# A change to a kernel

A Trainium2 kernel in raw Bass. Each change is traced through the code before it is run; then its result is given, and at the end why.

## The inputs

From the reference program:

~~~python
D_MODEL = 2048
BATCH = 1
SEQ = 256
DEPTH = 1
DEC_BATCH = 8
DEC_SEQ = 8
PAST_LEN = 2048
PAGE_SIZE = 128
LRU_WIDTH = D_MODEL // 2
LRU_BLOCKS = 16
LRU_BLOCK = LRU_WIDTH // LRU_BLOCKS
LRU_C = 8.0
CONV_WIDTH = 4
DN_HEAD_DIM = 128
DN_HEADS = (D_MODEL // 2) // DN_HEAD_DIM
DN_DK = DN_HEAD_DIM
DN_DV = DN_HEAD_DIM
DN_QK = DN_HEADS * DN_DK
DN_VW = DN_HEADS * DN_DV
DN_CHUNK = 64
POOL_WIDTH = D_MODEL // 2
POOL_WINDOWS = (2, 4, 8, 16)
POOL_GROUPS = 4
POOL_GROUP = POOL_WIDTH // POOL_GROUPS
POOL_BUF = 15
D_FF = 4 * D_MODEL
EPS = 1e-6
IN_SPLITS = (LRU_WIDTH, LRU_WIDTH, DN_QK, DN_QK, DN_VW, DN_VW, DN_HEADS, DN_HEADS, POOL_WIDTH, D_MODEL, D_MODEL, D_MODEL)
D_IN = sum(IN_SPLITS)
kernel_name = 'hybrid_rglru_deltanet_pool_step'
~~~

The reference program's inputs, by name, type and shape:

~~~text
x_prompt: float32 [1, 256, 2048]
x_sample: float32 [8, 8, 2048]
state_lru_h: float32 [1, 8, 1024]
state_lru_conv: float32 [1, 8, 3, 1024]
state_dn_s: float32 [1, 8, 8, 128, 128]
state_dn_conv: float32 [1, 8, 3, 3072]
state_pool: float32 [1, 8, 15, 1024]
norm_mix: float32 [1, 2048]
w_in: float32 [1, 2048, 13328]
lru_conv_w: float32 [1, 4, 1024]
lru_conv_b: float32 [1, 1024]
lru_gate_a_w: float32 [1, 16, 64, 64]
lru_gate_a_b: float32 [1, 1024]
lru_gate_x_w: float32 [1, 16, 64, 64]
lru_gate_x_b: float32 [1, 1024]
lru_lambda: float32 [1, 1024]
dn_conv_w: float32 [1, 4, 3072]
dn_a_log: float32 [1, 8]
dn_dt_bias: float32 [1, 8]
dn_norm_w: float32 [1, 128]
pool_w: float32 [1, 4, 256, 256]
pool_scale: float32 [1, 1024]
w_br_lru: float32 [1, 1024, 2048]
w_br_dn: float32 [1, 1024, 2048]
w_br_pool: float32 [1, 1024, 2048]
w_out: float32 [1, 2048, 2048]
norm_mlp: float32 [1, 2048]
w_up: float32 [1, 2048, 8192]
w_down: float32 [1, 8192, 2048]
norm_final: float32 [2048]
~~~

## The kernel

This version passes the check below. Parts that the changes do not touch are left out, as marked.

~~~python
from contextlib import ExitStack
import numpy as np
import concourse.bass as bass
from concourse import mybir
ALU = mybir.AluOpType
ACT = mybir.ActivationFunctionType
F32 = mybir.dt.float32
F32R = mybir.dt.float32r
P = 128
D = 2048
NP, DB, DT = 256, 8, 8
NS = DB * DT
N = NP + NS
W = D // 2
FF = 4 * D
KD, KW = D // P, W // P
# ... lines 17 to 26 left out
CT = 32
C_MIX, C_MLP, C_FIN, C_CW = 0, KD, 2 * KD, 3 * KD
# ... lines 29 to 37 left out
LRU_N, LRU_T = QKV_N + 6 * 8, QKV_T + 6 * 4
GPL_N, GPL_T = LRU_N + 4 * 8, LRU_T + 4 * 4
POOL_N, POOL_T = GPL_N + 4 * 12, GPL_T + 4 * 8
GPP_N, GPP_T = POOL_N + 16, POOL_T + 8
# ... lines 42 to 45 left out
class Chain:
    def __init__(self, eng, sem):
        self.eng, self.sem, self.n, self.loop = eng, sem, 0, None
    def link(self, ins):
        ins.then_inc(self.sem, 1)
        self.n += 1
        if self.loop is None:
            self.eng.wait_ge(self.sem, self.n)
        else:
            it, start, first, per = self.loop
            self.eng.wait_ge(self.sem, it * per + (self.n - first * per))
# ... lines 57 to 59 left out
    def leave(self, times, name):
        _, start, _, per = self.loop
        assert self.n - start == per, (name, self.n - start)
        self.n, self.loop = start + times * per, None
def cols(t, index, width, lo=0, n=None, rows=P):
    n = width if n is None else n
    if isinstance(index, int):
        return t[0:rows, index * width + lo:index * width + lo + n]
    return t[0:rows, bass.ds(index * width + lo, n)]
def build(nc, A):
    with ExitStack() as ctx:
# ... lines 71 to 80 left out
        MG = sb("merged", KD * N)
# ... lines 82 to 90 left out
        PRM = sb("params", NPAR)
        R = sb("rms_scale", N)
        GS = sb("gate", 2 * N)
        RN, BG = sb("qk_scale_rows", N), sb("beta_gamma_rows", N)
        RS, SELS = sb("rows_split", 2 * N, F32R), sb("row_pickers", 2 * P, F32R)
        COL = sb("token_columns", 3 * 56)
# ... lines 97 to 109 left out
        def scr(lo, n, rows=P):
            return SCR[0:rows, lo:lo + n]
        CI, CO, PAD = scr(0, CT * 24), scr(768, CT * 27), [scr(1632, 347), scr(1984, 347)]
        CV, TR, TI, TH, G2, GL, AA = (scr(2336 + 2 * N * i, 2 * N) for i in range(7))
        GWT = scr(2336 + 14 * N, 4 * P)
# ... lines 115 to 120 stand in the diff
        VT, XX, YY = scr(2 * N, N), scr(3 * N, N), scr(4 * N, N)
        o = 5 * N + 64
        XT, KT, QT, KB, EG, COMB, DTM, LT, QKD = (
# ... lines 124 to 126 left out
        VB, KBG, KDC = scr(o, 3 * P), scr(o + 3 * P, 3 * P), scr(o + 6 * P, 3 * P)
# ... lines 128 to 145 left out
        AX = [ctx.enter_context(nc.psum_tensor(f"aux{i}", [P, 512], F32)) for i in range(4)]
# ... lines 147 to 156 left out
        prefix_ready, tail_copied, conv_ready, th_ready, qkv_ready = map(sem, (
# ... lines 158 to 161 left out
        (gw_loaded, gates_psum, gate_tanh, la_ready, a_ready, m_ready, root_ready, h_ready, lho_copied,
         gsq_ready, gin_ready, gth_ready) = map(sem, (
            "gw_loaded", "gates_psum", "gate_tanh", "log_a_ready", "a_ready", "one_minus_a2", "root_ready",
            "h_ready", "lho_copied", "gelu_sq", "gelu_in", "gelu_tanh"))
        of_ready, ohi_ready, o_ready = sem("of_ready"), sem("ohi_ready"), sem("o_ready")
# ... lines 167 to 185 left out
        out_stored, y_stored = sem("out_stored"), sem("y_stored")
# ... lines 187 to 189 left out
        def _(sp):
# ... lines 191 to 193 left out
            def load(n0, per, it, j, w, row, col):
# ... lines 195 to 198 left out
                rows = w[row:row + 512] if isinstance(row, int) else w[bass.ds(row, 512)]
# ... lines 200 to 202 left out
            def first(j):
# ... lines 204 to 210 left out
            def gated(it, n0, name):
                for s in range(2):
                    for j in range(4):
                        load(n0, 12, it, 6 * s + j, A["w_in"], j * 512, it * 512 + (G0[name] + s * 256))
                    for j in range(2):
                        load(n0, 12, it, 6 * s + 4 + j, A["w_back"], BACK[name] + j * 512, it * 512 + s * 256)
# ... lines 217 to 263 left out
        def _(pool):
            ch = Chain(pool, pool_step)
# ... lines 266 to 318 left out
            pool.dma_start(CI, A["conv_in"]).then_inc(conv_in_loaded, 16)
            pool.dma_start(GWT, A["gates"][:, 0:4 * P]).then_inc(gw_loaded, 16)
# ... lines 321 to 343 left out
            def history(strip, strips_done, ct, evac):
                if strips_done is not None:
                    pool.wait_ge(conv_ready, strips_done)
                    pool.wait_ge(tail_copied, strips_done)
                for m in range(2):
                    ins = pool.tensor_copy(
                        PAD[m][:, NP + 3:347].rearrange("p (b t) -> p b t", b=DB)[:, :, 0:CW - 1],
                        cols(CI, ct, 24, 24 * m, 24).rearrange("p (b t) -> p b t", b=DB))
                ins.then_inc(prefix_ready, 1)
                pool.wait_ge(evacuated, evac)
                for m in range(2):
                    pool.tensor_copy(cols(CO, ct, 27, 27 * m, 3), PAD[m][:, NP:NP + 3])
                    ins = pool.tensor_copy(
                        cols(CO, ct, 27, 27 * m + 3, 24).rearrange("p (b t) -> p b t", b=DB),
                        PAD[m][:, NP + 3:347].rearrange("p (b t) -> p b t", b=DB)[:, :, DT:DT + 3])
                ins.then_inc(tail_copied, 1)
            history(0, None, 0, 2 + BANKS)
            with pool.Fori(1, 12) as s:
# ... lines 362 to 367 stand in the diff
                    ins = pool.tensor_copy(cols(LHO, it, 18, 9 * m + 1, 8),
                                           TR[:, m * N + NP + DT - 1:(m + 1) * N:DT])
                ins.then_inc(lho_copied, 1)
            def gate_weights(it):
                pool.wait_ge(gates_psum, it)
                pool.dma_start(GWT, cols(A["gates"], it, 4 * P)).then_inc(gw_loaded, 16)
            lru(0)
# ... lines 375 to 393 stand in the diff
                pool.wait_ge(dt_exp, h + 1)
                pool.tensor_tensor(DTM, DTM, MASKI[:], ALU.mult).then_inc(dtm_ready, 1)
                pool.wait_ge(khat_ready, h + 1)
# ... lines 397 to 403 stand in the diff
                pool.dma_start(A["p_out"][h], S1).then_inc(ss_stored, 16)
                pool.wait_ge(ss_stored, h * 32 + 32)
            def clear_rows():
                for t in (XT, LT, XX, YY, QKD):
                    pool.memset(t[NS:P, NP:N], 0.0)
                for t in (VB, KBG, KDC):
# ... lines 410 to 422 stand in the diff
            ups = UP.rearrange("p (m c) -> p m c", m=2)
            ch.link(pool.memset(ups[:, :, 0:PB], 0.0))
            pool.wait_ge(pool_loaded, 32)
# ... lines 426 to 442 left out
                        samples[m][:, :, DT:DT + PB])
                ins.then_inc(ptail_copied, 1)
            pool.wait_ge(ptail_copied, GROUPS)
# ... lines 446 to 452 stand in the diff
                if s:
                    pool.wait_ge(zb_psum, s)
                for m in range(2):
# ... lines 456 to 458 left out
            pool.wait_ge(o_ready, 12)
            pool.dma_start(X2, A["x"]).then_inc(x2_loaded, 16)
# ... lines 461 to 470 left out
        def joined(a, b):
            return {i: [*a.get(i, ()), *b.get(i, ())] for i in {*a, *b}}
        def walk(split, n0, per, it, tiles, after):
            for j in range(tiles):
                split(n0, per, it, j)
                for step in after.get(j + 1, ()):
                    step()
        def walk_ahead(split, n0, per, it, tiles, after):
            split(n0, per, it, 0)
            for j in range(tiles):
                if j + 1 < tiles:
                    split(n0, per, it, j + 1)
                for step in after.get(j + 1, ()):
# ... lines 484 to 490 stand in the diff
                steps[4 * s - 1] = [lambda s=s: silu(s)]
            for i, part in enumerate((0, 1, 6, 2, 4, 5)):
                steps[10 + 4 * i] = [lambda part=part: rows(part)]
            return steps
# ... lines 495 to 510 stand in the diff
        @block.scalar
        def _(act):
            ch = Chain(act, act_step)
            act.dma_start(PRM[:], A["params"]).then_inc(const_loaded, 16)
            act.dma_start(LH0[:], A["lru_h0"]).then_inc(const_loaded, 16)
            def split(n0, per, it, j):
                n = n0 + it * per + j
# ... lines 518 to 520 left out
                act.activation(HI[:, slot * TILE:(slot + 1) * TILE], RAW[:, slot * TILE:(slot + 1) * TILE],
                               ACT.Copy).then_inc(hi_ready, 1)
            def root(n, rows=P):
# ... lines 524 to 528 left out
            for g in range(4):
# ... lines 530 to 532 left out
                for k in range(4 * g, 4 * g + 4):
                    if k % 2 == 0:
                        act.wait_ge(x_loaded[k // 2], 16)
                    act.activation(XH[:, k * N:(k + 1) * N], MG[:, k * N:(k + 1) * N], ACT.Copy,
                                   scale=PRM[:, C_MIX + k:C_MIX + k + 1]).then_inc(xhi_ready, 1)
                split(0, 8, 0, 2 * g + 1)
                for i in (2 * g, 2 * g + 1):
                    act.activation(QKV[:, 2 * i * N:2 * (i + 1) * N], MG[:, 2 * i * N:2 * (i + 1) * N],
                                   ACT.Square).then_inc(sqx_ready, 1)
            def silu(strip):
                act.wait_ge(conv_ready, strip + 1)
                act.activation(TH, CV, ACT.Tanh).then_inc(th_ready, 1)
            def row_scalars(part):
# ... lines 546 to 552 left out
                if part == 2:
                    act.wait_ge(row_e, 1)
                    act.activation(ROW[8], ROW[7], ACT.Exp, scale=-1.0).then_inc(row_f, 1)
# ... lines 556 to 570 left out
            steps = qkv_steps(lambda: root(1), silu, row_scalars)
# ... lines 572 to 580 left out
            def qk_squares(i):
# ... lines 582 to 584 left out
                for r in range(4 * i, 4 * i + 4):
                    if r >= 8:
                        act.wait_ge(sq_used, 1 + r - 7)
                    act.activation(SQ8[:, r % 8 * N:(r % 8 + 1) * N], QKV[:, r * N:(r + 1) * N],
                                   ACT.Square).then_inc(qk_sq, 1)
            def lru_step(it, k):
                if k == 0:
                    act.wait_ge(gates_psum, it + 1)
                    for m in range(2):
                        act.activation(TR[:, m * N:(m + 1) * N], AX[2 * m][:, 0:N], ACT.Tanh, scale=0.5,
                                       bias=cols(PRM, it, 2, C_GA + m, 1))
                        ins = act.activation(TI[:, m * N:(m + 1) * N], AX[2 * m + 1][:, 0:N], ACT.Tanh, scale=0.5,
                                             bias=cols(PRM, it, 2, C_GX + m, 1))
                    ins.then_inc(gate_tanh, 1)
                elif k == 1:
                    act.wait_ge(la_ready, it + 1)
                    ch.link(act.activation(AA, TR, ACT.Exp))
                    act.activation(TH, TR, ACT.Tanh)
                    act.activation(G2, AA, ACT.Square).then_inc(a_ready, 1)
                elif k == 2:
                    act.wait_ge(m_ready, it + 1)
# ... lines 606 to 616 stand in the diff
            def lru(it, after):
                walk_ahead(split, LRU_N, 8, it, 8, after)
            lru(0, {**{i + 1: [lambda i=i: qk_squares(i)] for i in range(3)},
                    4: [lambda: silu(11), lambda: qk_squares(3)],
                    6: [lambda: row_scalars(3)], 7: [lambda: root(2)]})
            for it in range(1, 4):
                lru(it, lru_steps(lru_step, it - 1))
            def gate(it, s, t0, g0):
                act.wait_ge(evacuated, it * 8 + (t0 + 4 * s + 2 + BANKS))
                act.activation(GS[:], GS[:], ACT.Tanh, scale=0.5).then_inc(gate_ready, 1)
            def dn_step(h, k):
                if k == 0:
                    act.wait_ge(bc_psum, h + 1)
                    act.wait_ge(dt_ready, h + 1)
                    act.activation(DTM, DTM, ACT.Exp).then_inc(dt_exp, 1)
                    act.activation(EG, AX[2][:, 0:N], ACT.Exp)
                    act.activation(VT, cols(QKV, h, N, V0), ACT.Copy).then_inc(vt_ready, 1)
                elif k == 1:
                    act.wait_ge(tok_psum, h + 1)
# ... lines 636 to 642 stand in the diff
                    ins.then_inc(tok_scaled, 1)
                elif k == 15:
                    act.wait_ge(uw_psum, h + 1)
                    act.activation(W0, AX[0][:, 0:P], ACT.Copy)
                    act.activation(U12[:, 0:P], AX[0][:, P:2 * P], ACT.Copy)
                    act.activation(U12[0:NS, P:2 * P], AX[0][0:NS, 2 * P:3 * P], ACT.Copy)
                    act.activation(COMB[:, P:N], AX[1][:, P:N], ACT.Copy, scale=-1.0).then_inc(w0_ready, 1)
# ... lines 650 to 671 stand in the diff
                act.wait_ge(dn_done, HEADS)
                act.activation(OSQ, QKV[:, V0:V0 + 8 * N], ACT.Square).then_inc(osq_ready, 1)
            def z_gate(s):
                act.wait_ge(evacuated, Z_T + 2 * s + 2 + BANKS)
                act.activation(ZT, GS[:], ACT.Tanh, scale=0.5).then_inc(zr_tanh, 1)
                act.wait_ge(of_ready, 8 + s + 1)
                act.activation(OH[:, 2 * s * N:2 * (s + 1) * N], O1, ACT.Copy).then_inc(ohi_ready, 1)
            walk(split, Z_N, 16, 0, 16, {**late(3, GPP_T, 4), 4: [o_squares], 6: [lambda: root(3)],
                                         8: [lambda: z_gate(0)], 12: [lambda: z_gate(1)], 16: [lambda: z_gate(2)]})
            def merged_hi(strip):
                act.wait_ge(merged_ready, strip + 1)
                act.activation(cols(MH, strip, 2 * N), cols(MG, strip, 2 * N), ACT.Copy, scale=0.5) \
                    .then_inc(mhi_ready, 1)
            def gated_dn(it, after):
# ... lines 686 to 692 left out
            def residual(s):
# ... lines 694 to 696 left out
                act.activation(GS[:], cols(X2, s, 2 * N), ACT.Square).then_inc(sq2_ready, 1)
                for m in range(2):
                    ins = act.activation(cols(XH, s, 2 * N, m * N, N), cols(X2, s, 2 * N, m * N, N), ACT.Copy,
                                         scale=cols(PRM, s, 2, C_MLP + m, 1))
# ... lines 701 to 706 left out
            def relu2(it, s):
# ... lines 708 to 711 left out
                act.activation(OH[:, 2 * s * N:2 * (s + 1) * N], HF, ACT.Copy).then_inc(hf_ready, 1)
# ... lines 713 to 715 left out
            def last_squares(d):
                act.wait_ge(evacuated, 7 * 24 + MLP_T + 8 + 2 * d + 2 + BANKS)
                act.wait_ge(sq2_used, 8 + d)
                act.activation(GS[:], X2[:, 2 * d * N:2 * (d + 1) * N], ACT.Square).then_inc(sq2_ready, 1)
                if d < 6:
                    for c in (2 * d, 2 * d + 1):
                        ins = act.activation(MG[:, c * N:(c + 1) * N], X2[:, c * N:(c + 1) * N], ACT.Copy,
                                             scale=PRM[:, C_FIN + c:C_FIN + c + 1])
# ... lines 724 to 739 left out
        def _(dve):
            ch = Chain(dve, dve_step)
            link = ch.link
            dve.sem_inc(lo_ready, RING)
            dve.sem_inc(evacuated, BANKS)
            def tt(out, a, b, op):
                return dve.tensor_tensor(out, a, b, op)
            def ts(out, a, s1, op0, s2=None, op1=None):
                return dve.tensor_scalar(out, a, s1, s2, op0, op1) if op1 is not None else \
                    dve.tensor_scalar(out, a, s1, None, op0)
            def stt(out, a, s, b, op0, op1):
                return dve.scalar_tensor_tensor(out=out, in0=a, scalar=s, in1=b, op0=op0, op1=op1)
            def split(n0, per, it, j):
                slot = (n0 + it * per + j) % RING
                dve.wait_ge(hi_ready, it * per + (n0 + j + 1))
                t = slice(slot * TILE, (slot + 1) * TILE)
                tt(LO[:, t], RAW[:, t], HI[:, t].bitcast(F32), ALU.subtract).then_inc(lo_ready, 1)
            def tile_done(n0, per, it, j):
                dve.wait_ge(tile_used, it * per + (n0 + j + 1 + RING))
            def rsqrt(n, ss, t0, t1, t2, out, inv_n, rows_scale=None):
                link(ts(t0, ss, inv_n, ALU.mult, EPS, ALU.add))
                dve.sem_inc(var_ready, 1)
# ... lines 762 to 800 left out
            def conv(n0, per, it, j, t, tval, strip, first, ct, bias):
                tile_done(n0, per, it, j)
                if not first:
                    dve.wait_ge(tail_copied, strip)
# ... lines 805 to 824 left out
            def silu(strip):
# ... lines 826 to 831 left out
                stt(cols(QKV, strip, 2 * N), TH, 1.0, CV, ALU.add, ALU.mult).then_inc(qkv_ready, 1)
# ... lines 833 to 836 left out
            def row_scalars(part):
# ... lines 838 to 846 left out
                elif part == 1:
# ... lines 848 to 850 left out
                    dve.sem_inc(row_c, 1)
# ... lines 852 to 857 left out
                elif part == 2:
# ... lines 859 to 868 left out
                    dve.sem_inc(row_e, 1)
# ... lines 870 to 874 left out
                elif part == 5:
# ... lines 876 to 884 left out
                    dve.sem_inc(row_g, 1)
                elif part == 3:
# ... lines 887 to 890 left out
                    dve.sem_inc(row_cols, 1)
# ... lines 892 to 898 left out
            steps = qkv_steps(rms_first, silu, row_scalars)
# ... lines 900 to 903 left out
            def row_norms():
# ... lines 905 to 907 left out
                dve.sem_inc(row_beg, 1)
# ... lines 909 to 911 left out
            def lru_step(it, k):
                if k == 0:
                    dve.wait_ge(gate_tanh, it + 1)
                    for m in range(2):
                        c = slice(m * N, (m + 1) * N)
                        ins = ts(TR[:, c], TR[:, c], 1.0, ALU.add, cols(NSP, it, 2, m, 1), ALU.mult)
                    ins.then_inc(la_ready, 1)
                    stt(TI, TI, 1.0, CV, ALU.add, ALU.mult)
                elif k == 1:
                    dve.wait_ge(a_ready, it + 1)
                    stt(TH, G2, 1.0, TH, ALU.add, ALU.mult).then_inc(m_ready, 1)
                elif k == 2:
                    dve.wait_ge(root_ready, it + 1)
                    link(stt(TI, TR, 0.5, TI, ALU.mult, ALU.mult))
                    for m in range(2):
                        first = slice(m * N + NP, (m + 1) * N, DT)
                        ins = tt(G2[:, m * DB:(m + 1) * DB], AA[:, first],
                                 cols(LH0, it, 2 * DB, m * DB, DB), ALU.mult)
                    link(ins)
                    for m in range(2):
                        first = slice(m * N + NP, (m + 1) * N, DT)
                        tt(TI[:, first], TI[:, first], G2[:, m * DB:(m + 1) * DB], ALU.add)
                        ins = dve.memset(AA[:, first], 0.0)
                    link(ins)
                    for m in range(2):
                        c = slice(m * N, (m + 1) * N)
                        ins = dve.tensor_tensor_scan(TR[:, c], AA[:, c], TI[:, c], 0.0, ALU.mult, ALU.add)
                    ins.then_inc(h_ready, 1)
                elif k == 3:
                    tile_done(LRU_N, 8, it, 7)
                    for m in range(2):
# ... lines 943 to 955 stand in the diff
                walk(split, LRU_N, 8, it, 8, {**after, 8: [lambda: lru_conv(it)]})
            lru(0, {4: [lambda: silu(11)], 6: [lambda: row_scalars(3)], 7: [row_norms]})
            for it in range(1, 4):
                lru(it, lru_steps(lru_step, it - 1))
            def gate(n0, t0, it, s):
                tile_done(n0, 12, it, 6 * s + 3)
                dve.wait_ge(evacuated, it * 8 + (t0 + 4 * s + BANKS))
                for m in range(2):
                    tt(GS[:, m * N:(m + 1) * N], MB[m][:, 0:N], R[:], ALU.mult).then_inc(evacuated, 1)
            def merge(n0, t0, g0, it, s, branch):
                tile_done(n0, 12, it, 6 * s + 5)
                dve.wait_ge(gate_ready, it * 2 + (g0 + s + 1))
                for m in range(2):
                    dst = GS[:, m * N:(m + 1) * N] if branch else cols(MG, it, 4 * N, (2 * s + m) * N, N)
                    stt(dst, GS[:, m * N:(m + 1) * N], 1.0, MB[2 + m][:, 0:N], ALU.add, ALU.mult) \
                        .then_inc(evacuated, 1)
                if not branch:
                    return
                dve.wait_ge(evacuated, it * 8 + (t0 + 4 * s + 4 + BANKS))
                sums = cols(MG, it, 4 * N, 2 * s * N, 2 * N)
                ins = tt(sums, sums, GS[:], ALU.add)
                if branch == 1:
                    link(ins)
                    return
                ins.then_inc(merged_ready, 1)
                dve.wait_ge(mhi_ready, it * 2 + (s + 1))
                stt(cols(ML, it, 4 * N, 2 * s * N, 2 * N), sums, 0.5,
                    cols(MH, it, 4 * N, 2 * s * N, 2 * N).bitcast(F32), ALU.mult, ALU.subtract) \
                    .then_inc(mlo_ready, 1)
            both = ((P, slice(0, NP), True), (NS, slice(NP, N), False))
            def dn_step(h, k):
                if k == 0:
                    dve.wait_ge(bc_psum, h + 1)
                    for c, (n, lo, hi) in enumerate(((P, 0, P), (P, P, 2 * P), (NS, NP, N))):
                        ins = ts(DTM[0:n, lo:hi], AX[2][0:n, lo:hi], cols(COL, h, 1, c * 56 + 8, 1, n),
                                 ALU.subtract, 0.0, ALU.min)
                    ins.then_inc(dt_ready, 1)
                    link(tt(KT, cols(QKV, h, N, 8 * N), AX[0][:, 0:N], ALU.mult))
                    tt(QT, cols(QKV, h, N), AX[1][:, 0:N], ALU.mult)
# ... lines 995 to 1007 stand in the diff
                       m, ALU.mult)
                    link(tt(YY[0:NS, NP:N], LT[0:NS, NP:N], M1T[0:NS, 0:NS], ALU.mult))
                    idb = ident[:, None, :].to_broadcast([P, 2, P])
# ... lines 1011 to 1016 stand in the diff
                    dve.tensor_copy(XX[0:NS, NP:N], AX[0][0:NS, NP:N]).then_inc(x_ready, 1)
                elif k < 15 and k % 2:
                    level = (k - 3) // 2
# ... lines 1020 to 1024 left out
                    if level < 2:
                        ins = tt(YY[0:NS, NP:N], AX[1][0:NS, NP:N], m[0:NS, 0:NS], ALU.mult)
                    ins.then_inc(y_ready, 1)
                elif k < 15:
# ... lines 1029 to 1040 left out
                elif k == 17:
                    dve.wait_ge(w1_psum, h + 1)
                    tt(U12[:, 0:P], U12[:, 0:P], AX[1][:, P:2 * P], ALU.add)
                    link(tt(U12[0:NS, P:2 * P], U12[0:NS, P:2 * P], AX[1][0:NS, 2 * P:3 * P], ALU.add))
                    tt(WX.rearrange("p (b v) -> p b v", b=DB), U12[0:NS, None, P:2 * P].to_broadcast([NS, DB, P]),
                       BM[0:NS, :, None].to_broadcast([NS, DB, P]), ALU.mult).then_inc(w_ready, 1)
                elif k == 18:
                    dve.wait_ge(fin_psum, h + 1)
                    dve.tensor_copy(cols(QKV, h, N, V0, NP), AX[3][:, 0:NP])
                    tt(cols(QKV, h, N, V0 + NP, NS), AX[3][:, NP:N], WS[:, NS:2 * NS], ALU.add)
                    stt(S1, S1, EG[:, NP - 1:NP], AX[2][:, 0:P], ALU.mult, ALU.add)
                    for b in range(DB):
                        t = NP + DT * b + DT - 1
                        c = slice(b * P, (b + 1) * P)
# ... lines 1055 to 1069 stand in the diff
            def pool_sums(g):
                w = 2 << g
                tile_done(POOL_N, 16, 0, 4 * g + 3)
                if g == 0:
                    dve.wait_ge(ss_stored, 4 * 32)
                if g:
                    dve.wait_ge(ptail_copied, g)
                for m in range(2):
                    scaled(2 * g + m, ups[:, m, PB:PB + NP],
                           ups[:, m, PB + NP:455].rearrange("p (b t) -> p b t", b=DB)[:, :, PB:PB + DT])
                dve.wait_ge(evacuated, POOL_T + 2 * g + 2 + BANKS)
                dve.wait_ge(pfx_ready, g + 1)
                src = ups
                for i in range(g + 1):
                    dst = (SA, SB_)[i % 2].rearrange("p (m c) -> p m c", m=2)
                    lo, s = (2 << i) - 1, 1 << i
                    link(tt(dst[:, :, lo:455], src[:, :, lo:455], src[:, :, lo - s:455 - s], ALU.add))
                    src = dst
                link(tt(F16[:].rearrange("p (m c) -> p m c", m=2), src[:, :, PB:PB + 16],
                        RC[:, None, 16 * g:16 * (g + 1)].to_broadcast([P, 2, 16]), ALU.mult))
                for m in range(2):
                    tt(DD[:, m * N:m * N + 16], F16[:, 16 * m:16 * (m + 1)], ups[:, m, PB:PB + 16], ALU.subtract)
                    stt(DD[:, m * N + 16:m * N + NP], src[:, m, PB + 16:PB + NP], 1.0 / w,
                        ups[:, m, PB + 16:PB + NP], ALU.mult, ALU.subtract)
                    v3 = lambda t: t[:, m, PB + NP:455].rearrange("p (b t) -> p b t", b=DB)[:, :, PB:PB + DT]
                    ins = stt(DD[:, m * N + NP:(m + 1) * N].rearrange("p (b t) -> p b t", b=DB), v3(src), 1.0 / w,
                              v3(ups), ALU.mult, ALU.subtract)
                ins.then_inc(d_ready, 1)
            def pool_out(g):
                dve.wait_ge(py_psum, g + 1)
                for m in range(2):
                    c = 2 * g + m
                    ins = ts(DD[:, m * N:(m + 1) * N], AX[m][:, 0:N], PRM[:, C_PS + c:C_PS + c + 1], ALU.mult)
                ins.then_inc(of_ready, 1)
                dve.wait_ge(ohi_ready, 4 + g + 1)
                c = slice(2 * g * N, 2 * (g + 1) * N)
                tt(OL[:, c], DD, OH[:, c].bitcast(F32), ALU.subtract).then_inc(o_ready, 1)
            steps = late(3, GPL_N, GPL_T, 0, 0, 0)
            steps[8] = [lambda: pool_sums(0)]
# ... lines 1109 to 1116 stand in the diff
                dve.wait_ge(o_ss_psum, 1)
                rsqrt(3, AX[2][0:16, 0:N], ZRM[0], ZRM[1], RT[0][0:16], RO, 1.0 / P).then_inc(ro_ready, 1)
            def z_out(s):
# ... lines 1120 to 1128 left out
                link(stt(ZT, ZT, 1.0, GS[:], ALU.add, ALU.mult))
                stt(O1, O1, PRM[:, C_DNW:C_DNW + 1], ZT, ALU.mult, ALU.mult).then_inc(of_ready, 1)
                dve.wait_ge(ohi_ready, 8 + s + 1)
                c = slice(2 * s * N, 2 * (s + 1) * N)
                tt(OL[:, c], O1, OH[:, c].bitcast(F32), ALU.subtract).then_inc(o_ready, 1)
            steps = late(3, GPP_N, GPP_T, 8, 4, 1)
# ... lines 1135 to 1176 left out
            def mlp(it, after):
                own = {8 + 4 * s: [lambda s=s: relu2(it, s)] for s in range(4)}
# ... lines 1179 to 1197 left out
            dve.sem_inc(tok_var, 1)
# ... lines 1199 to 1215 left out
        def _(pe):
            pe.sem_inc(tile_used, RING)
# ... lines 1218 to 1221 left out
            def tile(n0, per, t0, tper, it, j, t, kb, blocks, xh, xl, wait=None, between=(), half=None):
                slot = (n0 + it * per + j) % RING
                pe.wait_ge(lo_ready, it * per + (n0 + j + 1 + RING))
                if wait is not None:
                    pe.wait_ge(*wait)
                for m in range(2):
                    if kb == 0:
                        pe.wait_ge(evacuated, it * tper + (t0 + t + m + 1))
# ... lines 1230 to 1276 left out
            def strip(n0, per, t0, tper, it, j, t, xh, xl, waits=None, tiles=4, between=None):
                for i in range(tiles):
                    tile(n0, per, t0, tper, it, j + i, t, 4 * i, 4 * tiles, xh, xl,
                         None if waits is None else waits(i), (between or {}).get(j + i, ()))
# ... lines 1281 to 1318 left out
            def dn_step(h, k, first):
                def mm(out, a, b):
                    return pe.matmul(out, a, b, start=True, stop=True)
                if k == 0:
                    pe.wait_ge(rm_ready, h + 1)
                    if first:
                        pe.wait_ge(o_ready, first)
# ... lines 1326 to 1342 left out
                elif k == 2:
                    pe.wait_ge(lt_ready, h + 1)
                    for n, lo, hi in units[0:2]:
                        pe.transpose(AX[0][:, lo:hi], XT[:, lo:hi], ident[:])
                    mm(AX[0][0:NS, NP:N], XT[:, NP:N], ident[:, 0:NS]).then_inc(xt_psum, 1)
# ... lines 1348 to 1381 left out
                elif k == 17:
# ... lines 1383 to 1385 left out
                    pe.transpose(AX[1][0:NS, 2 * P:3 * P], WS[:, 0:NS], ident[:]).then_inc(w1_psum, 1)
                elif k == 18:
                    pe.wait_ge(w_ready, h + 1)
                    pe.matmul(AX[3][:, P:2 * P], S1, COMB[:, N + P:N + 2 * P], start=True, stop=False)
                    pe.matmul(AX[3][:, P:2 * P], U12[:, 0:P], QKD[:, P:2 * P], start=False, stop=True)
                    mm(AX[3][:, NP:N], U12[:, P:2 * P], QKD[:, NP:N])
                    mm(AX[2][:, 0:P], KDC[:, P:2 * P], U12[:, 0:P])
                    for i in range(2):
                        ins = mm(AX[i][:, 0:512], KDC[:, 2 * P:3 * P], WXP[:, 512 * i:512 * (i + 1)])
                    ins.then_inc(fin_psum, 1)
# ... lines 1396 to 1404 stand in the diff
                          waits=(lambda i: (o_ready, o0 + 2 * (i + 1))) if first is not None and s == 0 else None,
                          tiles=2, between=between)
            gated(0, GPL_N, GPL_T, 0, 4, 0)
            for it in range(1, 4):
                gated(it, GPL_N, GPL_T, 0, None, 0)
            def pool_product(g):
                pe.wait_ge(d_ready, g + 1)
                if g == 0:
                    pe.wait_ge(pool_loaded, 32)
                    pe.wait_ge(dn_done, 4)
                else:
                    pe.wait_ge(o_ready, 4 + g)
                for m in range(2):
                    for k in range(2):
                        at = (2 * g + k) * GW_ + m * P
                        ins = pe.matmul(AX[m][:, 0:N], PW[:, at:at + P], DD[:, k * N:(k + 1) * N],
                                        start=k == 0, stop=k == 1)
                ins.then_inc(py_psum, 1)
            for g in range(GROUPS):
# ... lines 1424 to 1430 stand in the diff
                pe.wait_ge(osq_ready, 1)
                pe.wait_ge(dn_done, HEADS)
                for h in range(HEADS):
# ... lines 1434 to 1436 left out
            def z_rows(s):
                pe.wait_ge(zm_ready, s + 1)
                if s:
                    pe.wait_ge(o_ready, 8 + s)
# ... lines 1441 to 1443 left out
            for s in range(4):
                strip(Z_N, 16, Z_T, 8, 0, 4 * s, 2 * s, XH, XL,
                      between={1: [(7, o_sums)], 5: [(7, lambda: z_rows(0))], 9: [(7, lambda: z_rows(1))],
# ... lines 1447 to 1493 left out
def kernel(x_prompt, x_sample, state_lru_h, state_lru_conv, state_dn_s, state_dn_conv, state_pool,
# ... lines 1495 to 1526 left out
    A = {k: nc.dram_tensor("in_" + k, t.shape, F32, kind="ExternalInput").ap() for k, t in inputs.items()}
    A.update({k: nc.dram_tensor("out_" + k, s, F32, kind="ExternalOutput").ap() for k, s in outputs.items()})
    build(nc, A)
    r = run_bass_kernel_spmd(nc, [{"in_" + k: t for k, t in inputs.items()}], core_ids=[0]).results[0]
    rows = lambda k, n: r["out_" + k].reshape(P, -1, n).transpose(2, 1, 0).reshape(n, -1)
# ... lines 1532 to 1539 left out
~~~

## The check

Each version is built for the chip and then run in the instruction-level simulator with its race detector on. The run must end, and the outputs must be finite and agree with the reference within bounds. A version can fail by a data race, a semaphore race, a deadlock, NaN or inf, wrong values, a read of memory that it has not written, or a refusal by the build. The simulator fills memory that was never written with NaN and refuses most reads of bytes that still belong to an earlier tile.

## Change 1, to the kernel above

~~~diff
--- before.py
+++ after.py
@@ -115,6 +115,7 @@
         SEG = scr(2336 + 14 * N + 4 * P, N, 16)
         ROW = [SCR[0:16, 2976 + N * i:2976 + N * (i + 1)] for i in (0, 1, 2, 3, 6, 7, 8, 9, 10, 11)]
         SQ8, SQA = MG[:, 0:8 * N], MG[:, 0:2 * N]
+        GQ = (G2, G2, G2, MG[:, 14 * N:16 * N])
         HR = nc.alloc_sbuf_tensor_at("head_rows", [P, 2 * N], F32R, offset=at_qkv + 4 * 24 * N)
         RM = [HR[0:48, 0:N], HR[0:48, N:2 * N]]
         WX, WXP = scr(2 * N, 8 * P, NS), scr(2 * N, 8 * P)
@@ -362,6 +363,9 @@
                 history(s, s, s * 2, s * 2 + (2 + BANKS))
             def lru(it):
                 history(it + 12, it + 12, it * 2 + 24, it * 4 + (LRU_T + 2 + BANKS))
+                if it == 3:
+                    pool.wait_ge(tail_copied, 16)
+                    pool.dma_start(A["conv_out"], CO).then_inc(out_stored, 16)
                 pool.wait_ge(h_ready, it + 1)
                 for m in range(2):
                     pool.tensor_copy(cols(LHO, it, 18, 9 * m, 1), TR[:, m * N + NP - 1:m * N + NP])
@@ -375,19 +379,16 @@
             for it in range(1, 4):
                 gate_weights(it)
                 lru(it)
-            pool.wait_ge(tail_copied, 16)
+            pool.wait_ge(out_stored, 16)
             pool.wait_ge(lho_copied, 4)
-            pool.dma_start(A["conv_out"], CO).then_inc(out_stored, 16)
             pool.dma_start(A["lru_out"], LHO[:]).then_inc(out_stored, 16)
-            pool.wait_ge(out_stored, 32)
-            pool.wait_ge(o_ready, 4)
             def rows(h):
                 if h:
                     pool.wait_ge(bc_psum, h)
                 for i in range(2):
                     ins = pool.tensor_scalar(RM[i], RS[0:48, i * N:(i + 1) * N].bitcast(F32), ID2[0:48, h:h + 1],
                                              None, ALU.mult)
-                ins.then_inc(rm_ready, 1)
+                return ins
             def head(h, following):
                 pool.dma_start(SS.rearrange("p (b v) -> p b v", b=DB), A["s_in"][:, h].rearrange("b k v -> k b v")) \
                     .then_inc(ss_loaded, 16)
@@ -397,7 +398,7 @@
                 pool.wait_ge(vt_ready, h + 1)
                 pool.tensor_tensor(COMB[:, N:2 * N], QT, EG, ALU.mult).then_inc(qg_ready, 1)
                 if following:
-                    rows(h + 1)
+                    rows(h + 1).then_inc(rm_ready, 1)
                 pool.wait_ge(dn_done, h + 1)
                 pool.dma_start(A["s_out"][:, h].rearrange("b k v -> k b v"),
                                SS.rearrange("p (b v) -> p b v", b=DB)).then_inc(ss_stored, 16)
@@ -410,13 +411,15 @@
                     pool.memset(t[NS:P, 2 * P:3 * P], 0.0)
                 ch.link(pool.memset(U12[NS:P, P:2 * P], 0.0))
             def half(h0):
-                rows(h0)
+                ch.link(pool.memset(DTM, 0.0))
+                pool.sem_inc(rm_ready, 1)
                 clear_rows()
                 for h in range(h0, h0 + 3):
                     head(h, True)
                 head(h0 + 3, False)
             pool.wait_ge(row_beg, 2)
-            ch.link(pool.memset(DTM, 0.0))
+            rows(0)
+            pool.wait_ge(o_ready, 4)
             half(0)
             pool.dma_start(PI, A["pool_in"]).then_inc(pool_loaded, 16)
             pool.dma_start(PW, A["pool_w"]).then_inc(pool_loaded, 16)
@@ -446,7 +449,7 @@
             pool.dma_start(A["pool_out"], PO).then_inc(out_stored, 16)
             pool.wait_ge(out_stored, 48)
             pool.wait_ge(o_ready, 8)
-            ch.link(pool.memset(DTM, 0.0))
+            rows(4)
             half(4)
             pool.wait_ge(ro_ready, 1)
             for s in range(4):
@@ -484,7 +487,7 @@
                     step()
         def lru_steps(step, it):
             return {pos: [lambda k=k: step(it, k) for k in ks]
-                    for pos, ks in ((3, (0,)), (4, (1,)), (5, (2, 3)), (6, (4,)), (7, (5,)))}
+                    for pos, ks in ((3, (0,)), (4, (1,)), (5, (2, 3)), (6, (4,)), (7, (5, 6, 7)))}
         def qkv_steps(rms, silu, rows):
             steps = {0: [rms], 1: [lambda: silu(0)], 4: [lambda: silu(1)]}
             for s in range(2, 11):
@@ -495,16 +498,16 @@
         def down_tile(d):
             return 16 + d // 2 * 4 + 2 + d % 2
         def dn_place(k, peeled):
-            if peeled and k < 14:
-                return ((5, 3), (6, 1), (6, 4), (6, 6), (7, 0), (7, 2), (7, 4), (7, 6), (7, 7),
-                        (8, 1), (8, 2), (8, 4), (8, 6), (8, 7))[k]
+            if peeled:
+                after = (0, 6, 11, 14, 17, 21, 24, 28, 30, 33, 35, 38, 40, 43, 45, 48, 51, 54, 59)[k]
+                return 5 + after // 8, after % 8
             if k < 6:
                 return ((1, 7), (2, 5), (3, 7), (4, 2), (4, 5), (4, 7))[k]
             return (5 + (k - 6) // 2, (3, 7)[k % 2]) if k < 18 else (11, 6)
-        def dn_steps(step, h, peeled, late):
+        def dn_steps(step, h, late):
             steps = {}
             for k in range(19):
-                pos = dn_place(k, peeled)[0] + 4
+                pos = dn_place(k, False)[0] + 4
                 if (pos > 12) == late:
                     steps.setdefault(pos - 12 * late, []).append(lambda k=k: step(h, k))
             return steps
@@ -606,11 +609,11 @@
                     act.activation(TR, TH, ACT.Sqrt, scale=-1.0).then_inc(root_ready, 1)
                 elif k == 3:
                     act.wait_ge(evacuated, it * 4 + (LRU_T + 4 + BANKS))
-                    act.activation(G2, GL, ACT.Square).then_inc(gsq_ready, 1)
+                    act.activation(GQ[it], GL, ACT.Square).then_inc(gsq_ready, 1)
                 elif k == 4:
                     act.wait_ge(gin_ready, it + 1)
-                    act.activation(G2, G2, ACT.Tanh, scale=0.7978845608028654).then_inc(gth_ready, 1)
-                else:
+                    act.activation(GQ[it], GQ[it], ACT.Tanh, scale=0.7978845608028654).then_inc(gth_ready, 1)
+                elif k == 5:
                     act.wait_ge(of_ready, it + 1)
                     act.activation(cols(OH, it, 2 * N), GL, ACT.Copy).then_inc(ohi_ready, 1)
                     act.wait_ge(lho_copied, it + 1)
@@ -636,7 +639,9 @@
                     for c, n in enumerate((P, P, NS)):
                         act.activation(VB[0:n, c * P:(c + 1) * P], AX[2][0:n, c * P:(c + 1) * P], ACT.Copy,
                                        scale=cols(COL, h, 1, c * 56 + 16, 1, n))
-                    act.wait_ge(lt_ready, h + 1)
+                    for c, n in enumerate((P, P, NS)):
+                        act.activation(KBG[0:n, c * P:(c + 1) * P], AX[3][0:n, c * P:(c + 1) * P], ACT.Copy,
+                                       scale=cols(COL, h, 1, c * 56 + 48, 1, n))
                     for c, n in enumerate((P, P, NS)):
                         ins = act.activation(KDC[0:n, c * P:(c + 1) * P], AX[3][0:n, c * P:(c + 1) * P], ACT.Copy,
                                              scale=cols(COL, h, 1, c * 56 + 40, 1, n))
@@ -650,22 +655,24 @@
                 elif k == 16:
                     act.wait_ge(s1_psum, h + 1)
                     act.activation(S1, AX[2][:, 0:P], ACT.Copy).then_inc(s1_ready, 1)
-            def gated(it, n0, t0, h0, after, peeled=False):
-                own = {8: [lambda: gate(it, 0, t0, 0)]}
-                if h0 is not None:
-                    own = joined(own, dn_steps(dn_step, it + h0, peeled, False))
+            def gated(it, n0, t0, h0, after):
+                if it == 0:
+                    own = {8: [lambda: gate(0, 0, t0, 0)], 10: [lambda: dn_step(h0, 0)], 11: [lambda: dn_step(h0, 1)]}
+                else:
+                    own = joined({8: [lambda: gate(it, 0, t0, 0)]}, dn_steps(dn_step, it + h0, False))
                 walk(split, n0, 12, it, 12, joined(after, own))
             def late(it, t0, h0):
-                steps = {2: [lambda: gate(it, 1, t0, 0)]}
-                return steps if h0 is None else joined(steps, dn_steps(dn_step, it + h0, False, True))
-            gated(0, GPL_N, GPL_T, 0, lru_steps(lru_step, 3), True)
+                if it == 0:
+                    return {3: [lambda: gate(0, 1, t0, 0)], 4: [lambda: dn_step(h0, 15), lambda: dn_step(h0, 16)]}
+                return joined({2: [lambda: gate(it, 1, t0, 0)]}, dn_steps(dn_step, it + h0, True))
+            gated(0, GPL_N, GPL_T, 0, {4: [lambda k=k: lru_step(3, k) for k in (0, 3, 1, 4, 2)], 6: [lambda: lru_step(3, 5)]})
             for it in range(1, 4):
                 gated(it, GPL_N, GPL_T, 0, late(it - 1, GPL_T, 0))
             def pool_hi(g):
                 act.wait_ge(of_ready, 4 + g + 1)
                 act.activation(OH[:, 2 * g * N:2 * (g + 1) * N], DD, ACT.Copy).then_inc(ohi_ready, 1)
             walk(split, POOL_N, 16, 0, 16, {**late(3, GPL_T, 0), 12: [lambda: pool_hi(0)], 16: [lambda: pool_hi(1)]})
-            gated(0, GPP_N, GPP_T, 4, {4: [lambda: pool_hi(2)], 8: [lambda: pool_hi(3)]}, True)
+            gated(0, GPP_N, GPP_T, 4, {4: [lambda: pool_hi(2)], 6: [lambda: pool_hi(3)]})
             for it in range(1, 4):
                 gated(it, GPP_N, GPP_T, 4, late(it - 1, GPP_T, 4))
             def o_squares():
@@ -943,13 +950,15 @@
                         tt(GL[:, m * N:(m + 1) * N], MB[2 + m][:, 0:N], R[:], ALU.mult).then_inc(evacuated, 1)
                 elif k == 4:
                     dve.wait_ge(gsq_ready, it + 1)
-                    link(ts(G2, G2, 0.044715, ALU.mult, 1.0, ALU.add))
-                    tt(G2, G2, GL, ALU.mult).then_inc(gin_ready, 1)
-                else:
+                    link(ts(GQ[it], GQ[it], 0.044715, ALU.mult, 1.0, ALU.add))
+                    tt(GQ[it], GQ[it], GL, ALU.mult).then_inc(gin_ready, 1)
+                elif k == 5:
                     dve.wait_ge(gth_ready, it + 1)
-                    link(stt(GL, G2, 1.0, GL, ALU.add, ALU.mult))
+                    link(stt(GL, GQ[it], 1.0, GL, ALU.add, ALU.mult))
+                elif k == 6:
                     dve.wait_ge(h_ready, it + 1)
                     stt(GL, TR, 0.5, GL, ALU.mult, ALU.mult).then_inc(of_ready, 1)
+                else:
                     dve.wait_ge(ohi_ready, it + 1)
                     tt(cols(OL, it, 2 * N), GL, cols(OH, it, 2 * N).bitcast(F32), ALU.subtract).then_inc(o_ready, 1)
             def lru(it, after):
@@ -995,13 +1004,9 @@
                     tt(KB, KT, AX[3][:, 0:N], ALU.mult).then_inc(khat_ready, 1)
                 elif k == 1:
                     dve.wait_ge(tok_psum, h + 1)
-                    for c, n in enumerate((P, P, NS)):
-                        ts(KBG[0:n, c * P:(c + 1) * P], AX[3][0:n, c * P:(c + 1) * P],
-                           cols(COL, h, 1, c * 56 + 48, 1, n), ALU.mult)
                     dve.wait_ge(dtm_ready, h + 1)
                     for n, c, _ in both:
-                        tt(LT[0:n, c], AX[0][0:n, c], DTM[0:n, c], ALU.mult)
-                        ins = tt(QKD[0:n, c], AX[1][0:n, c], DTM[0:n, c], ALU.mult)
+                        ins = tt(LT[0:n, c], AX[0][0:n, c], DTM[0:n, c], ALU.mult)
                     link(ins)
                     m = M1T[:, None, :].to_broadcast([P, 2, P])
                     tt(YY[:, 0:NP].rearrange("p (c i) -> p c i", c=2), LT[:, 0:NP].rearrange("p (c i) -> p c i", c=2),
@@ -1011,6 +1016,8 @@
                     tt(XT[:, 0:NP].rearrange("p (c i) -> p c i", c=2), idb,
                        YY[:, 0:NP].rearrange("p (c i) -> p c i", c=2), ALU.subtract)
                     tt(XT[0:NS, NP:N], ident[0:NS, 0:NS], YY[0:NS, NP:N], ALU.subtract).then_inc(lt_ready, 1)
+                    for n, c, _ in both:
+                        tt(QKD[0:n, c], AX[1][0:n, c], DTM[0:n, c], ALU.mult)
                 elif k == 2:
                     dve.wait_ge(xt_psum, h + 1)
                     dve.tensor_copy(XX[:, 0:NP], AX[0][:, 0:NP])
@@ -1055,15 +1062,25 @@
                         ins = stt(SS[:, c], SS[:, c], EG[:, t:t + 1], AX[b // 4][:, b % 4 * P:(b % 4 + 1) * P],
                                   ALU.mult, ALU.add)
                     ins.then_inc(dn_done, 1)
-            def gated(it, n0, t0, g0, h0, branch, after, peeled=False):
-                own = {8: [lambda: gate(n0, t0, it, 0)], 10: [lambda: merge(n0, t0, g0, it, 0, branch)]}
-                if h0 is not None:
-                    own = joined(own, dn_steps(dn_step, it + h0, peeled, False))
+            def gated(it, n0, t0, g0, h0, branch, after):
+                gate0, merge0 = lambda: gate(n0, t0, it, 0), lambda: merge(n0, t0, g0, it, 0, branch)
+                dn = [lambda k=k: dn_step(h0, k) for k in range(19)]
+                own = {8: [gate0], 10: [merge0]}
+                if h0 is not None and it == 0:
+                    own = {8: [gate0], 9: [dn[0]], 10: [dn[1], dn[2]], 11: [dn[3], merge0, dn[4]], 12: [dn[5], dn[6]]}
+                elif h0 is not None:
+                    own = joined(own, dn_steps(dn_step, it + h0, False))
                 walk(split, n0, 12, it, 12, joined(after, own))
             def late(it, n0, t0, g0, h0, branch):
-                steps = {2: [lambda: gate(n0, t0, it, 1)], 4: [lambda: merge(n0, t0, g0, it, 1, branch)]}
-                return steps if h0 is None else joined(steps, dn_steps(dn_step, it + h0, False, True))
-            gated(0, GPL_N, GPL_T, 0, 0, 0, lru_steps(lru_step, 3), True)
+                gate1, merge1 = lambda: gate(n0, t0, it, 1), lambda: merge(n0, t0, g0, it, 1, branch)
+                dn = [lambda k=k: dn_step(h0, k) for k in range(19)]
+                if h0 is not None and it == 0:
+                    return {1: [dn[7], dn[8]], 2: [dn[9], dn[10], dn[11]], 3: [dn[12], gate1, dn[13], dn[14]],
+                            4: [dn[16]], 5: [dn[17], merge1, dn[18]]}
+                steps = {2: [gate1], 4: [merge1]}
+                return steps if h0 is None else joined(steps, dn_steps(dn_step, it + h0, True))
+            gated(0, GPL_N, GPL_T, 0, 0, 0, {4: [lambda k=k: lru_step(3, k) for k in (3, 0, 4, 1, 5, 2, 6)],
+                                            5: [lambda: lru_step(3, 7)]})
             for it in range(1, 4):
                 gated(it, GPL_N, GPL_T, 0, 0, 0, late(it - 1, GPL_N, GPL_T, 0, 0, 0))
             ups = UP.rearrange("p (m c) -> p m c", m=2)
@@ -1109,8 +1126,7 @@
             for g in (1, 2):
                 steps[8 + 4 * g] = [lambda g=g: pool_out(g - 1), lambda g=g: pool_sums(g)]
             walk(split, POOL_N, 16, 0, 16, steps)
-            gated(0, GPP_N, GPP_T, 8, 4, 1, {4: [lambda: pool_out(2), lambda: pool_sums(3)], 8: [lambda: pool_out(3)]},
-                  True)
+            gated(0, GPP_N, GPP_T, 8, 4, 1, {4: [lambda: pool_out(2), lambda: pool_sums(3)], 6: [lambda: pool_out(3)]})
             for it in range(1, 4):
                 gated(it, GPP_N, GPP_T, 8, 4, 1, late(it - 1, GPP_N, GPP_T, 8, 4, 1))
             def o_norm():
@@ -1396,9 +1412,12 @@
             def gated(it, n0, t0, h0, first, o0, between=None):
                 between = dict(between or {})
                 if h0 is not None:
-                    for k in range(19):
-                        j, b = dn_place(k, first is not None)
-                        between[j] = list(between.get(j, ())) + [(b, lambda k=k: dn_step(it + h0, k, first))]
+                    for h in (h0, it + h0) if it == 1 else (it + h0,):
+                        for k in range(19):
+                            j, b = dn_place(k, h == h0)
+                            j -= 12 * (it + h0 - h)
+                            if 0 <= j < 12:
+                                between[j] = list(between.get(j, ())) + [(b, lambda h=h, k=k: dn_step(h, k, first))]
                 for s in range(2):
                     strip(n0, 12, t0, 8, it, 6 * s, 4 * s, XH, XL, between=between)
                     strip(n0, 12, t0, 8, it, 6 * s + 4, 4 * s + 2, OH, OL,
@@ -1424,7 +1443,7 @@
                 strip(POOL_N, 16, POOL_T, 8, 0, 4 * g, 2 * g, XH, XL,
                       between={7: [(7, lambda: pool_product(0))], 11: [(7, lambda: pool_product(1))],
                                15: [(7, lambda: pool_product(2))]})
-            gated(0, GPP_N, GPP_T, 4, 8, 4, {3: [(7, lambda: pool_product(3))]})
+            gated(0, GPP_N, GPP_T, 4, 8, 4, {2: [(7, lambda: pool_product(3))]})
             for it in range(1, 4):
                 gated(it, GPP_N, GPP_T, 4, None, 4)
             def o_sums():
~~~

### Trace

1. Hunks in order.
- `GQ`: `GQ[3]` is `MG[:, 14 * N:16 * N]`; the others stay `G2`.
- Pool `lru(3)`: the `conv_out` DMA moves earlier; later waits become `out_stored` 16 and `lho_copied` 4; the wait for 32 goes.
- `rows` returns its instruction; `rows(0)` and `rows(4)` run before `half`, which now does the `DTM` memset and a bare `rm_ready` increment.
- `lru_steps`, `dn_place`, `dn_steps`: new positions; `k` 5 splits into 5, 6, 7.
- ACT: `KBG` moves here from DVE, and the `lt_ready` wait is dropped. DVE: `QKD` moves after `lt_ready`.
- ACT and DVE `gated`/`late`: hand placement for the first head of each half. PE: that head's `k` = 18 spills into `it == 1`. `pool_product(3)` and `pool_out(3)` move earlier.

2. `out_stored`. `history` runs once, 11 times in `Fori(1, 12)`, then 4 times in `lru`, so `tail_copied` reaches 16 exactly when `lru(3)` waits for it. The DMA of `CO` follows the completed copies. The next wait, 16, can be met only by `conv_out`, since `lru_out` is issued after it. `pool_out` later waits for 48, all three DMAs. Can `lru_out` be overtaken by a write to its source? It reads `LHO`, whose printed writers are the `lru` copies, ended by `lho_copied` 4. `CO` is scratch under `VT` (640 to 960 against 768 to 1632), but Pool raises `rm_ready` only after the wait for 16, and ACT writes `VT` only after `bc_psum`.

3. `rm_ready`. `half(0)` gives 1, then three `rows(h + 1).then_inc` give 4; `half(4)` gives 5 to 8. PE waits for `h + 1`, matching. Does the bare increment cover the two `tensor_scalar` writes to `RM`? `ch.link(pool.memset(DTM, 0.0))` waits for the later memset. The Trainium skill's GPSIMD page says completion needs all eight cores, each starting the next instruction once it finishes its share of the one before, so earlier `RM` writes are done by then. `rows(4)` still waits for `bc_psum` 4 before overwriting head 3's `RM`.

4. `rows(0)` before `o_ready` 4. It writes `HR`, placed at `at_qkv + 4 * 24 * N`, just past the 24 N columns of q, k and v, and reads `RS`, guarded by `row_beg` 2. What else lives at those bytes is in left-out lines. The scratch writes (`DTM`, `clear_rows`) still come after `o_ready` 4.

5. The last `lru` step. ACT runs 0, 3, 1, 4, 2, then 5; DVE runs 3, 0, 4, 1, 5, 2, 6, then 7.
- DVE 3 evacuates `GL`; ACT 0 gives `gate_tanh`; ACT 3 squares into `GQ[3]`.
- DVE 0 gives `la_ready`; DVE 4 needs `gsq_ready`; ACT 1 needs `la_ready` and writes `G2`.
- ACT 4 needs `gin_ready`; DVE 1 gives `m_ready`; DVE 5 needs `gth_ready`; ACT 2 gives `root_ready`; DVE 2 and 6 follow.
- No wait points backward. ACT 1 would clobber the square if it stood in `G2`; `GQ[3]` separates them. `MG` 14N to 16N is next written by `merge` at `it` 3, `s` 1, on DVE after DVE's own last read.

6. DVE 7 sits at position 5 and ACT 5 at position 6. DVE stalls after split 4 until ACT has split 5. PE tile 4 wants `o_ready` 2, already reached; tile 5 wants 4. Tile 5's load needs only an older slot. No cycle.

7. `KBG` on ACT. It reads `AX[3]` after `tok_psum`. Does DVE still touch `AX[3]` then? DVE's read for `KB` precedes `khat_ready`, and DVE step 1 now reads only `AX[0]` and `AX[1]`, while ACT reads `AX[2]` and `AX[3]`. The old `lt_ready` wait kept two readers off one bank, which the PSUM page calls a collision; that pair is gone. Pool clears `KBG` rows `NS:P` and ACT writes `0:NS` in the third block. PE's wait before reading `KBG` is left out; `tok_scaled` follows both `VB` and `KBG`.

8. `QKD` after `lt_ready`. PE `k` = 2 then writes only `AX[0]`, while DVE reads `AX[1]`: different banks. DVE's `x_ready` comes later on the same queue. The wait of PE's next `AX[1]` write is left out; if it is `x_ready`, the read is covered. The `QKD` reader at `k` = 18 follows `w_ready`.

9. Placement. `after` gives PE: `k` 0 at (5,0), 1 at (5,6), 2 at (6,3), 8 at (8,6), 14 at (10,5), 16 at (11,3), 17 at (11,6), 18 at (12,3). At `it` 0 the test `0 <= j < 12` drops 18; at `it` 1 with `h == h0`, `j` becomes 0. The other 18 give negative `j` there, so each step runs once. DVE covers 0 to 14 and 16 to 18; ACT covers 0, 1, 15, 16. A DVE branch for 15 is not printed, though lines 1029 to 1040 are hidden.

10. Does the tile ring allow it? PE at tile 8 waits in `k` = 8 for DVE 7, placed at position 1 of the next pass, after split 12. Likewise `k` = 1 in tile 5 plausibly needs ACT 0 after split 9, `k` = 16 needs ACT 15 after split 15, and `k` = 18 in tile 12 needs DVE 17 after split 16. The lead is 4 tiles and never 5, so `RING` must be at least 5; the old lead was 3. `RING` is in left-out lines. With 4 this deadlocks; the uniform ceiling of 4 fits a ring of 5 or more.

11. Banks along that path. `gate0` is at 8 (tile 3), `merge0` at 11 (tile 5), `gate1` at 15 (tile 9), `merge1` at 17 (tile 11). PE tile 10 needs `merge0`, tile 12 `gate1`, tile 16 `merge1`; each comes in time. ACT `gate(0, 1)` precedes ACT 15 and depends on DVE's `gate1`, which waits only for DVE 12 and tile 9. DVE 18 precedes the next head's step 0, since `joined` puts `late` first.

12. Pool branch. `pool_product(3)` at (2,7) needs `d_ready` 4 from `pool_sums(3)` after split 3: lead 1. `pool_out(3)` at 6 pairs with `pool_hi(3)` at 6, giving `o_ready` 8 for tile 5. It closes.

13. Weighing: every ordering on printed lines holds. The riskiest new access is ACT's square into `GQ[3]`, closed by `gsq_ready`, `gin_ready` and `gth_ready`. The remaining doubt is a deadlock if `RING` is 4, with the hidden occupant of `HR` second. A pass is the likelier forecast.

Verdict before the run: it passes the check (chance of passing: 72 in 100).

### Result

The version passed the check. It also gave the right result on a Trainium2 chip.

## Why change 1 passed

A near version failed with a data race:

~~~text
RaceCondition: Serialization hazard (Pool instruction with Q7 core 4 writing SBUF partitions 64-79 then Pool instruction with Q7 core 0 writing SBUF partitions 64-79): the earlier instruction is Pool instruction #218 and engine Pool is only synchronized with Pool instructions through #214 when the current instruction issues; two Q7 cores both reading, or both writing, the same 16 SBUF partitions at the same time can corrupt data and hang the Pool engine (seen on trn2 hardware). Make the Pool engine wait for the earlier instruction's completion before it issues the current one.
Earlier instruction:
[cut]
~~~

From that version to this one:

~~~diff
--- before.py
+++ after.py
@@ -412,5 +412,6 @@
                 ch.link(pool.memset(U12[NS:P, P:2 * P], 0.0))
             def half(h0):
-                pool.memset(DTM, 0.0).then_inc(rm_ready, 1)
+                ch.link(pool.memset(DTM, 0.0))
+                pool.sem_inc(rm_ready, 1)
                 clear_rows()
                 for h in range(h0, h0 + 3):
~~~

The easiest place to break is the seam in `half` between two Pool memsets that start at different partitions. `pool.memset(DTM, 0.0)` starts at partition 0, so partitions 64 to 79 belong to core 4. `clear_rows` then begins with `pool.memset(t[NS:P, NP:N], 0.0)`, and `NS` is 64: cores are counted from the start partition, so core 0 writes 64 to 79. Different tensors do not help; the message's rule is that two cores must not both write the same 16 partitions at once.

`ch.link(pool.memset(DTM, 0.0))` keeps it right. `link` increments Pool's chain semaphore on completion and makes Pool wait for that count before the next instruction issues.

The near version had `pool.memset(DTM, 0.0).then_inc(rm_ready, 1)`, which tells PE but makes Pool wait for nothing. Its message reports core 4, then core 0, writing 64-79. The instruction text is cut, but the pair is the `DTM` memset and a `clear_rows` memset: `rows` writes only partitions 0 to 47, and making Pool wait for the `DTM` memset ended the fault. In the kernel before the change, `DTM` was also linked, before `half`.

The replacement `pool.sem_inc(rm_ready, 1)` follows the chain wait. Each core finishes its share of an instruction before starting the next (GPSIMD page), so the earlier `rows` writes are done by then too.

The trace in hindsight. The forecast was right, but the trace never tested the hazard that separates the near version. Step 3 leans on the deciding line, `ch.link(pool.memset(DTM, 0.0))`, only to show that `RM` is written before `rm_ready`; it does not ask which cores write partitions 64 to 79.

Step 11 is false where `gate1` "waits only for DVE 12 and tile 9": `gate` also has `dve.wait_ge(evacuated, it * 8 + (t0 + 4 * s + BANKS))`, which DVE's own earlier increments meet.

Steps 4, 7, 8, 9 and 10 rested partly on left-out lines. The pass shows that the hidden `RING` does not deadlock here, and that the check found no fault from the occupant of `HR` or the unseen PE waits.

To carry over. When a Pool memset over all partitions is moved next to Pool memsets that start at partition 64, map each one's cores from its own start partition and check that Pool itself waits for the first to complete; an increment on another engine's semaphore does not do that.
